# Reordering of the recurrent-gate edge matmuls on TensorE and of the matching gate evacuation order on ScalarE

A Trainium2 kernel in raw Bass, reviewed for correctness before it was run.

## The reference

~~~python
import jax
import jax.numpy as jnp
from jax import lax
import numpy as np
D_MODEL = 1024
BATCH = 1
SEQ = 256
DEPTH = 2
DEC_BATCH = 8
DEC_SEQ = 8
PAST_LEN = 1024
PAGE_SIZE = 128
N_META = 16
N_HEADS = 16
N_KV_HEADS = 2
HEAD_DIM = D_MODEL // N_HEADS
GROUP = N_HEADS // N_KV_HEADS
ATT_W = N_HEADS * HEAD_DIM
KV_W = N_KV_HEADS * HEAD_DIM
WINDOW = 128
BLOCK = 128
ATT_SCALE = HEAD_DIM ** -0.5
REC_W = 5 * D_MODEL // 4
REC_BLOCKS = 16
REC_BW = REC_W // REC_BLOCKS
CONV_W = 4
LRU_C = 8.0
D_FF = 3 * D_MODEL
N_EXPERTS = 8
TOP_K = 2
EXPERT_FF = 3 * D_MODEL // 2
N_DENSE = (DEPTH + 1) // 2
N_MOE = DEPTH // 2
IN_SIZES = (ATT_W, KV_W, KV_W, REC_W, REC_W, D_MODEL, D_MODEL)
IN_W = sum(IN_SIZES)
RMS_EPS = 1e-6
kernel_name = 'hybrid_swa_sink_rglru_moe_step'
def rmsnorm(x, g):
    xf = x.astype(jnp.float32)
    y = xf * lax.rsqrt(jnp.mean(xf * xf, axis=-1, keepdims=True) + RMS_EPS)
    return (y * g.astype(jnp.float32)).astype(x.dtype)
def swiglu(h, w_gate, w_up, w_down):
    return (jax.nn.silu(h @ w_gate) * (h @ w_up)) @ w_down
def moe_ffn(h, w_router, b_router, w_gate, w_up, w_down):
    logits = (h @ w_router).astype(jnp.float32) + b_router.astype(jnp.float32)
    top_v, top_i = lax.top_k(logits, TOP_K)
    top_w = jax.nn.softmax(top_v, axis=-1)
    combine = jnp.sum(jax.nn.one_hot(top_i, N_EXPERTS, dtype=jnp.float32) * top_w[..., None], axis=-2)
    out = jnp.zeros_like(h)
    for e in range(N_EXPERTS):
        out = out + combine[..., e:e + 1].astype(h.dtype) * swiglu(h, w_gate[e], w_up[e], w_down[e])
    return out
def sink_softmax(s, mask, sinks):
    s = jnp.where(mask, s, -jnp.inf)
    sk = sinks[:, :, None, None]
    m = jnp.maximum(jnp.max(s, axis=-1, keepdims=True), sk)
    p = jnp.exp(s - m)
    return p / (jnp.sum(p, axis=-1, keepdims=True) + jnp.exp(sk - m))
def banded_window_attention(q, k, v, sinks):
    b, l = q.shape[0], q.shape[1]
    pad = (-l) % BLOCK
    lp = l + pad
    nb = lp // BLOCK
    def to_blocks(t, *tail):
        return jnp.pad(t, ((0, 0), (pad, 0), (0, 0), (0, 0))).reshape(b, nb, BLOCK, *tail)
    qb = to_blocks(q, N_KV_HEADS, GROUP, HEAD_DIM)
    kb = to_blocks(k, N_KV_HEADS, HEAD_DIM)
    vb = to_blocks(v, N_KV_HEADS, HEAD_DIM)
    def with_prev(t):
        prev = jnp.concatenate([jnp.zeros_like(t[:, :1]), t[:, :-1]], axis=1)
        return jnp.concatenate([prev, t], axis=2)
    kk = with_prev(kb)
    vv = with_prev(vb)
    qpos = jnp.arange(lp).reshape(nb, BLOCK) - pad
    kpos = qpos[:, :1] - BLOCK + jnp.arange(2 * BLOCK)[None, :]
    d = qpos[:, :, None] - kpos[:, None, :]
    mask = (kpos[:, None, :] >= 0) & (d >= 0) & (d <= WINDOW)
    s = jnp.einsum('bnqkgd,bnskd->bnkgqs', qb, kk, preferred_element_type=jnp.float32) * ATT_SCALE
    p = sink_softmax(s, mask[:, None, None], sinks.reshape(N_KV_HEADS, GROUP).astype(jnp.float32))
    o = jnp.einsum('bnkgqs,bnskd->bnqkgd', p.astype(vv.dtype), vv)
    o = o.reshape(b, lp, ATT_W)[:, pad:]
    return o, k[:, -WINDOW:], v[:, -WINDOW:]
def cached_window_attention(q, k, v, cache_k, cache_v, sinks):
    b, s_new = q.shape[0], q.shape[1]
    kk = jnp.concatenate([cache_k.astype(k.dtype), k], axis=1)
    vv = jnp.concatenate([cache_v.astype(v.dtype), v], axis=1)
    qpos = PAST_LEN + jnp.arange(s_new)
    kpos = PAST_LEN - WINDOW + jnp.arange(WINDOW + s_new)
    d = qpos[:, None] - kpos[None, :]
    mask = (d >= 0) & (d <= WINDOW)
    qg = q.reshape(b, s_new, N_KV_HEADS, GROUP, HEAD_DIM)
    s = jnp.einsum('bqkgd,bskd->bkgqs', qg, kk, preferred_element_type=jnp.float32) * ATT_SCALE
    p = sink_softmax(s, mask, sinks.reshape(N_KV_HEADS, GROUP).astype(jnp.float32))
    o = jnp.einsum('bkgqs,bskd->bqkgd', p.astype(vv.dtype), vv).reshape(b, s_new, ATT_W)
    return o, kk[:, -WINDOW:], vv[:, -WINDOW:]
def rglru_branch(xr, conv_prev, h_prev, pos, w_conv, b_conv, w_a, b_a, w_i, b_i, lam):
    b, l = xr.shape[0], xr.shape[1]
    xp = jnp.concatenate([conv_prev.astype(xr.dtype), xr], axis=1)
    xc = b_conv
    for j in range(CONV_W):
        xc = xc + xp[:, j:j + l] * w_conv[j]
    xb = xc.reshape(b, l, REC_BLOCKS, REC_BW)
    gate_a = jnp.einsum('blnc,ncd->blnd', xb, w_a).reshape(b, l, REC_W) + b_a
    gate_x = jnp.einsum('blnc,ncd->blnd', xb, w_i).reshape(b, l, REC_W) + b_i
    r = jax.nn.sigmoid(gate_a.astype(jnp.float32))
    i = jax.nn.sigmoid(gate_x.astype(jnp.float32))
    log_a = -LRU_C * r * jax.nn.softplus(-lam.astype(jnp.float32))
    a = jnp.exp(log_a)
    mult = jnp.where((pos == 0)[None, :, None], 1.0, jnp.sqrt(-jnp.expm1(2.0 * log_a)))
    bt = mult * i * xc.astype(jnp.float32)
    bt = bt.at[:, 0].add(a[:, 0] * h_prev.astype(jnp.float32))
    def combine(left, right):
        a_l, b_l = left
        a_r, b_r = right
        return a_l * a_r, a_r * b_l + b_r
    _, h = lax.associative_scan(combine, (a, bt), axis=1)
    h = h.astype(xr.dtype)
    return h, h[:, -1], xp[:, -(CONV_W - 1):]
def mixer_block(x, pos, attend, conv_prev, h_prev, p, l):
    b, n = x.shape[0], x.shape[1]
    hn = rmsnorm(x, p['ln_mix'][l])
    z = hn @ p['w_in'][l]
    offs = np.cumsum(IN_SIZES)[:-1].tolist()
    q, k, v, xr, yr, ga, gr = jnp.split(z, offs, axis=-1)
    q = q.reshape(b, n, N_HEADS, HEAD_DIM)
    k = k.reshape(b, n, N_KV_HEADS, HEAD_DIM)
    v = v.reshape(b, n, N_KV_HEADS, HEAD_DIM)
    att, k_state, v_state = attend(l, q, k, v, p['attn_sinks'][l])
    rec, h_last, conv_state = rglru_branch(
        xr, conv_prev, h_prev, pos, p['w_conv'][l], p['b_conv'][l], p['w_rg_a'][l], p['b_rg_a'][l],
        p['w_rg_i'][l], p['b_rg_i'][l], p['rg_lambda'][l])
    rec = rec * jax.nn.gelu(yr)
    merged = jax.nn.sigmoid(ga) * (att @ p['w_att_proj'][l]) + jax.nn.sigmoid(gr) * (rec @ p['w_rec_proj'][l])
    return x + merged @ p['w_out'][l], k_state, v_state, conv_state, h_last
def run_trunk(x, pos, attend, conv_prev, h_prev, p):
    ks, vs, cs, hs = [], [], [], []
    for l in range(DEPTH):
        x, k_s, v_s, c_s, h_s = mixer_block(x, pos, attend, conv_prev[l], h_prev[l], p, l)
        hf = rmsnorm(x, p['ln_ffn'][l])
        j = l // 2
        if l % 2 == 0:
            x = x + swiglu(hf, p['w_ffn_gate'][j], p['w_ffn_up'][j], p['w_ffn_down'][j])
        else:
            x = x + moe_ffn(hf, p['w_router'][j], p['b_router'][j], p['w_exp_gate'][j],
                            p['w_exp_up'][j], p['w_exp_down'][j])
        ks.append(k_s)
        vs.append(v_s)
        cs.append(c_s)
        hs.append(h_s)
    return rmsnorm(x, p['ln_final']), jnp.stack(ks), jnp.stack(vs), jnp.stack(cs), jnp.stack(hs)
def setup_inputs(seed: int = 0) -> dict:
    key = jax.random.key(seed)
    ks = jax.random.split(key, 40)
    f32 = jnp.float32
    def nrm(k, shape, scale):
        return jax.random.normal(k, shape, f32) * scale
    a0 = jax.random.uniform(ks[30], (DEPTH, REC_W), f32, minval=0.9, maxval=0.999)
    s0 = a0 ** (1.0 / LRU_C)
    return {
        'x_prompt': nrm(ks[0], (BATCH, SEQ, D_MODEL), 1.0),
        'x_sample': nrm(ks[1], (DEC_BATCH, DEC_SEQ, D_MODEL), 1.0),
        'cache_k': nrm(ks[2], (DEPTH, DEC_BATCH, WINDOW, N_KV_HEADS, HEAD_DIM), 1.0),
        'cache_v': nrm(ks[3], (DEPTH, DEC_BATCH, WINDOW, N_KV_HEADS, HEAD_DIM), 1.0),
        'state_conv': nrm(ks[4], (DEPTH, DEC_BATCH, CONV_W - 1, REC_W), 1.0),
        'state_rglru': nrm(ks[5], (DEPTH, DEC_BATCH, REC_W), 0.5),
        'meta_tokens': nrm(ks[6], (N_META, D_MODEL), 1.0),
        'ln_mix': 1.0 + nrm(ks[7], (DEPTH, D_MODEL), 0.02),
        'w_in': nrm(ks[8], (DEPTH, D_MODEL, IN_W), D_MODEL ** -0.5),
        'attn_sinks': nrm(ks[9], (DEPTH, N_HEADS), 0.5),
        'w_conv': nrm(ks[10], (DEPTH, CONV_W, REC_W), CONV_W ** -0.5),
        'b_conv': nrm(ks[11], (DEPTH, REC_W), 0.01),
        'w_rg_a': nrm(ks[12], (DEPTH, REC_BLOCKS, REC_BW, REC_BW), REC_BW ** -0.5),
        'b_rg_a': nrm(ks[13], (DEPTH, REC_W), 0.01),
        'w_rg_i': nrm(ks[14], (DEPTH, REC_BLOCKS, REC_BW, REC_BW), REC_BW ** -0.5),
        'b_rg_i': nrm(ks[15], (DEPTH, REC_W), 0.01),
        'rg_lambda': jnp.log(s0) - jnp.log1p(-s0),
        'w_att_proj': nrm(ks[16], (DEPTH, ATT_W, D_MODEL), ATT_W ** -0.5),
        'w_rec_proj': nrm(ks[17], (DEPTH, REC_W, D_MODEL), REC_W ** -0.5),
        'w_out': nrm(ks[18], (DEPTH, D_MODEL, D_MODEL), D_MODEL ** -0.5),
        'ln_ffn': 1.0 + nrm(ks[19], (DEPTH, D_MODEL), 0.02),
        'w_ffn_gate': nrm(ks[20], (N_DENSE, D_MODEL, D_FF), D_MODEL ** -0.5),
        'w_ffn_up': nrm(ks[21], (N_DENSE, D_MODEL, D_FF), D_MODEL ** -0.5),
        'w_ffn_down': nrm(ks[22], (N_DENSE, D_FF, D_MODEL), D_FF ** -0.5),
        'w_router': nrm(ks[23], (N_MOE, D_MODEL, N_EXPERTS), D_MODEL ** -0.5),
        'b_router': nrm(ks[24], (N_MOE, N_EXPERTS), 0.01),
        'w_exp_gate': nrm(ks[25], (N_MOE, N_EXPERTS, D_MODEL, EXPERT_FF), D_MODEL ** -0.5),
        'w_exp_up': nrm(ks[26], (N_MOE, N_EXPERTS, D_MODEL, EXPERT_FF), D_MODEL ** -0.5),
        'w_exp_down': nrm(ks[27], (N_MOE, N_EXPERTS, EXPERT_FF, D_MODEL), EXPERT_FF ** -0.5),
        'ln_final': 1.0 + nrm(ks[28], (D_MODEL,), 0.02),
    }
def reference(x_prompt, x_sample, cache_k, cache_v, state_conv, state_rglru, meta_tokens, ln_mix, w_in,
              attn_sinks, w_conv, b_conv, w_rg_a, b_rg_a, w_rg_i, b_rg_i, rg_lambda, w_att_proj, w_rec_proj,
              w_out, ln_ffn, w_ffn_gate, w_ffn_up, w_ffn_down, w_router, b_router, w_exp_gate, w_exp_up,
              w_exp_down, ln_final):
    p = dict(ln_mix=ln_mix, w_in=w_in, attn_sinks=attn_sinks, w_conv=w_conv, b_conv=b_conv, w_rg_a=w_rg_a,
             b_rg_a=b_rg_a, w_rg_i=w_rg_i, b_rg_i=b_rg_i, rg_lambda=rg_lambda, w_att_proj=w_att_proj,
             w_rec_proj=w_rec_proj, w_out=w_out, ln_ffn=ln_ffn, w_ffn_gate=w_ffn_gate, w_ffn_up=w_ffn_up,
             w_ffn_down=w_ffn_down, w_router=w_router, b_router=b_router, w_exp_gate=w_exp_gate,
             w_exp_up=w_exp_up, w_exp_down=w_exp_down, ln_final=ln_final)
    bp = x_prompt.shape[0]
    meta = jnp.broadcast_to(meta_tokens.astype(x_prompt.dtype)[None], (bp, N_META, D_MODEL))
    xp = jnp.concatenate([meta, x_prompt], axis=1)
    pos_p = jnp.arange(xp.shape[1])
    conv0 = jnp.zeros((DEPTH, bp, CONV_W - 1, REC_W), x_prompt.dtype)
    h0 = jnp.zeros((DEPTH, bp, REC_W), x_prompt.dtype)
    def attend_prompt(l, q, k, v, sinks):
        return banded_window_attention(q, k, v, sinks)
    y_p, new_k_prompt, new_v_prompt, new_conv_prompt, new_h_prompt = run_trunk(
        xp, pos_p, attend_prompt, conv0, h0, p)
    y_prompt = y_p[:, N_META:]
    pos_s = PAST_LEN + jnp.arange(x_sample.shape[1])
    def attend_sample(l, q, k, v, sinks):
        return cached_window_attention(q, k, v, cache_k[l], cache_v[l], sinks)
    y_sample, new_k_sample, new_v_sample, new_conv_sample, new_h_sample = run_trunk(
        x_sample, pos_s, attend_sample, state_conv, state_rglru, p)
    return (y_prompt, y_sample, new_k_prompt, new_v_prompt, new_conv_prompt, new_h_prompt,
            new_k_sample, new_v_sample, new_conv_sample, new_h_sample)
_drawn_inputs = setup_inputs
def setup_inputs(seed=0):
    import zlib
    import numpy as np
    out = dict(_drawn_inputs(seed))
    spreads = {}
    factors = {'attn_sinks': 4.426, 'b_rg_a': 6.026, 'b_rg_i': 8.0, 'ln_final': 2.727}
    for name, (base, spread) in spreads.items():
        noise = np.random.default_rng([zlib.crc32(name.encode()), seed]).standard_normal(out[name].shape)
        drawn = base * np.exp(spread * noise) if base else spread * noise
        out[name] = jnp.asarray(drawn.astype(out[name].dtype))
    for name, factor in factors.items():
        out[name] = (out[name] * factor).astype(out[name].dtype)
    return out
~~~

## The kernel before

This version passed the check below.

Parts that the change does not touch are left out, as marked.

~~~python
from contextlib import ExitStack
import numpy as np
import concourse.bass as bass
from concourse import mybir
F32 = mybir.dt.float32
F32R = mybir.dt.float32r
I32 = mybir.dt.int32
U32 = mybir.dt.uint32
ALU = mybir.AluOpType
ACT = mybir.ActivationFunctionType
AX = mybir.AxisListType.X
P = 128
D = 1024
KD = D // P
META, SEQ, SB, SS = 16, 256, 8, 8
TP = META + SEQ
TS = SB * SS
T = TP + TS
WIN = 128
HD = 64
REC = 1280
KR = REC // P
CW = 4
EP = CW - 1 + SS
EXT = CW - 1 + TP + SB * EP
FF = 3072
KF = FF // P
EFF = 1536
NE = 8
SLOTS = 128
EPS = 1e-6
BASE_ADDR = 16512
NT, TR = 3, T // 3
CH = 8 * P
N_IN = 46
N_G, N_A, N_R, N_O = 8, 8, 10, 8
N_Q, N_MG = 20, 16
C_I, N_I = N_Q - 2, N_MG + 2
N_U = 12
C_G = N_Q + N_MG
C_Y = C_G + N_G
C_A = C_Y + KR
C_R = C_A + N_A
C_O = C_R + N_R
K1 = 6
N_OWN_Y = 5
OWN_GELU = 7
A_BANK = [2, 6, 7, 3, 0, 1, 2, 6]
A_SCANS = {0: (4, 5), 1: (6, 7), 2: (8, 9)}
A_RECT = {0: (2, 3), 1: (4,), 2: (5,), 3: (6, 7), 4: (8,), 5: (9,)}
REC_AT = {3: (0, 1), 4: (2, 3, 4), 5: (5, 6), 6: (7, 8, 9)}
N_MIX = N_IN + N_G + N_A + N_R + N_O
N_FFN = 3 * KF
N_EXP = 36
N_MOE = NE * N_EXP
BASE = [0, N_MIX + N_FFN]
RING = 4
C_SIDE = C_G + 4
N_BANKS = 6
MRING, MSPLIT, LEAD = 18, 8, 7
N_OWN = 2
N_NEXT = 4
NR = 6
N_WARM = (9, 6, 3, 2)
SC_BANK = [0, 1, 4, 5, 6, 7, 2, 3]
TOK_BANK = [2, 3, 4, 5, 6, 2]
DUMP = T
OUT = slice(META, T)
QUARTER = (T - META) // 4
# ... lines 70 to 75 left out
ATT_UNITS = [("A", 0), ("A", 1), ("B", 0), ("B", 1), ("A", 2), ("A", 3)] + [("B", u) for u in range(2, 8)] +\
    [("C", 0)] + [("D", u) for u in range(4)]
NU = len(ATT_UNITS)
SERIES = 4
N_BLOCKS = (NU - 1) // SERIES + 1
N_PT = 7
CONVS_AHEAD = {14: (0,), 15: (1,), 17: (2,)}
CONVS_FIRST = {1: (3,), 2: (4, 5), 3: (6,), 4: (8,)}
CONVS_LAST = {3: (7,), 4: (9,)}
ATT_W = {"A": 128, "B": 256, "C": 144, "D": 136}
ATT_N = {"A": 4, "B": 2, "C": 2, "D": 2}
SINK0 = {"A": 0, "B": 16, "C": 32, "D": 34}
def place(u):
    return (u - 1) % SERIES if u else 0
def score_bank(u, g):
    return 2 + 2 * (place(u) // 2) + g
def turn_bank(u):
    return 2 + place(u) if u else 6
def out_bank(u):
    return 6 + place(u) // 2
def beside(u):
    return u + 1 - place(u) % 2 if u else 0
def units(b):
    return range(max(SERIES * b - SERIES + 1, 0), min(SERIES * b + 1, NU))
def block_chunks(b):
    return range(SERIES * b, min(SERIES * b + SERIES, N_I))
CONST_SIZES = [("ident", 128), ("ones", 128), ("mA", 256), ("mB", 256), ("mC", 144), ("mD", 136),
               ("tri", 128), ("iota", 128), ("rank", 24), ("valid", 24)]
PAR_SIZES = [("ln_mix", 8), ("ln_ffn", 8), ("w_conv", 40), ("b_conv", 10), ("b_a", 10), ("b_i", 10),
             ("lam", 10), ("sinks", 36)]
def offsets(sizes):
    out, at = {}, 0
    for name, n in sizes:
        out[name] = (at, at + n)
        at += n
    return out, at
CONST, N_CONST = offsets(CONST_SIZES)
PAR, N_PAR = offsets(PAR_SIZES)
GATE_IN = [[0, 1], [0, 1, 2], [1, 2, 3], [2, 3, 4], [3, 4]]
GATE_SLOT = {(i, k): n for part in ((0, 1, 2), (3, 4)) for n, (i, k) in enumerate((i, k) for i in part for k in GATE_IN[i])}
GATE_ORDER = ((0, 4, 1, 2, 3), (0, 1, 2, 3, 4))
STATE_IN = KR * (SB * 3 + SB)
STATE_OUT = KR * (3 + SB * 3 + 1 + SB)
def build_step(nc, w_mix, w_ffn, w_moe, x_in, consts_in, par_in, misc_in, state_in, kc_in, vc_in,
               o_y, o_kp, o_vp, o_ks, o_vs, o_state):
    with ExitStack() as ctx:
        slab = ctx.enter_context(nc.sbuf_tensor("slab", [P, 212800 // 4], F32))
        base = BASE_ADDR
        used = {}
        def at(name, shape, dt, off):
            n = int(np.prod(shape[1:])) * 4
            assert off + n <= 212800, (name, off + n)
            used[name] = (off, off + n)
            return nc.alloc_sbuf_tensor_at(name, shape, dt, offset=base + off)
        x = at("x", [P, KD, T], F32, 0)
        raw_at = [10752 + 4096 * i for i in range(RING)] + [114368]
        raw = [at(f"raw{i}", [P, CH], F32, a) for i, a in enumerate(raw_at)]
        wlo = [at(f"wlo{i}", [P, 8, P], F32R, a) for i, a in enumerate(raw_at)]
        whi = [at(f"whi{i}", [P, 8, P], F32R, 27136 + 4096 * i if i < RING else 118464) for i in range(RING + 1)]
        xnh = at("xnh", [P, KD, T], F32R, 43520)
        xnl = at("xnl", [P, KD, T], F32R, 54272)
        atth = at("atth", [P, KD, T], F32R, 156736)
        attl = at("attl", [P, KD, T], F32R, 65024)
        qkx = at("qkx", [P, 20, T], F32, 65024)
        gates = at("gates", [P, 16, T], F32, 92864)
        yr = at("yr", [P, KR, T], F32, 114368)
        R_, E_, XC_, I_ = 127808, 142208, 156736, 171136
        rg = at("rg", [P, KR, T], F32, R_)
        h_in = at("h_in", [P, KR, SB], F32, R_ + 4 * KR * T)
        ext = at("ext", [P, KR, EXT], F32, E_)
        xc = at("xc", [P, KR, T], F32, XC_)
        ig = at("ig", [P, KR, T], F32, I_)
        xch = at("xch", [P, KR, T], F32R, 78464)
        xcl = at("xcl", [P, KR, T], F32R, E_)
        vnew = at("vnew", [P, SB, P], F32, I_)
        sp = [at(f"sp{i}", [P, 512], F32, I_ + 4096 + 2048 * i) for i in range(SERIES)]
        pt = [at(f"pt{i}", [P, 4, P], F32, R_ + 2048 * i) for i in range(N_PT)]
        asq = at("asq", [P, KR, T], F32, E_)
        mul = at("mul", [P, KR, T], F32, 78464)
        hs = at("hs", [P, KR, T], F32, E_)
# ... lines 156 to 197 left out
        tok_d = nc.dram_tensor("tok_d", [T + SLOTS, D], F32)
        ysum_d = nc.dram_tensor("ysum_d", [T + SLOTS, D], F32)
# ... lines 200 to 237 left out
        ps = [ctx.enter_context(nc.psum_tensor(f"ps{i}", [P, 512], F32)) for i in range(8)]
        def sem(name):
            return ctx.enter_context(nc.semaphore(name))
# ... lines 241 to 243 left out
        mraw_loaded = [sem(f"mraw_loaded{i}") for i in range(MRING)]
        hi_done, lo_done, pe_chunk = sem("hi_done"), sem("lo_done"), sem("pe_chunk")
        raw_half, second_half, hi_half, lo_half = sem("raw_half"), sem("second_half"), sem("hi_half"), sem("lo_half")
        mhi_done, mlo_done, mpe_chunk = sem("mhi_done"), sem("mlo_done"), sem("mpe_chunk")
# ... lines 248 to 273 left out
        tok_written, zero_set, zero_done = sem("tok_written"), sem("zero_set"), sem("zero_done")
        edges_mm, whole_mm = sem("edges_mm"), sem("whole_mm")
        logits_mm = sem("logits_mm")
        rms3_done = sem("rms3_done")
# ... lines 278 to 322 left out
        def _(sy):
# ... lines 324 to 332 left out
            def stream(src, c0, first, n):
                with sy.Fori(0, (n - first) // 4) as i:
                    for j in range(4):
                        c = c0 + first + j
                        sy.wait_ge(pe_chunk, i * 4 + (c + 1 - RING))
                        sy.dma_start(raw[slot(c)][:, :], src[i * 4 + (first + j)]).then_inc(raw_loaded[slot(c)], 16)
            def mix(l, first, n):
# ... lines 340 to 342 left out
                for j in range(C_SIDE + 1, C_SIDE + 8):
                    sy.wait_ge(pe_chunk, c0 + j - RING + (j > C_SIDE + RING))
                    sy.dma_start(raw[slot(c0 + j)][:, :], w_mix[l, j]).then_inc(raw_loaded[slot(c0 + j)], 16)
                stream(w_mix[l], c0, C_SIDE + 8, n)
# ... lines 347 to 352 left out
            mix(1, 0, N_MIX - RING)
            sy.wait_ge(pe_chunk, BASE[1] + C_O)
            sy.wait_ge(mg_split, 2 * KD)
            for j in range(MRING):
                if j in (4, 6, 8, 10):
                    c = N_MIX - RING + j // 2 - 2
                    sy.wait_ge(pe_chunk, BASE[1] + c + 1 - RING)
                    sy.dma_start(raw[slot(BASE[1] + c)][:, :], w_mix[1, c]).then_inc(raw_loaded[slot(BASE[1] + c)], 16)
                sy.dma_start(mraw[j][:, :], w_moe[j]).then_inc(mraw_loaded[j], 16)
# ... lines 362 to 375 left out
        def _(pool):
# ... lines 377 to 384 left out
            for l in range(2):
# ... lines 386 to 402 left out
                pool.tensor_copy(seqs(ext)[:, :, :, 0:3], stin[:, 0:240].rearrange("p (k b j) -> p k b j", k=KR, b=SB))\
                    .then_inc(ext_history, 1)
                pool.wait_ge(pe_chunk, BASE[l] + N_U)
                if l == 0:
                    pool.wait_ge(zero_set, 1)
# ... lines 408 to 495 left out
        def _(act):
# ... lines 497 to 543 left out
            for l in range(2):
                c0, u0 = BASE[l], NU * l
                root(2 * l)
                def project(m0, n, tile0):
                    with act.Fori(0, n // 4) as i:
                        for j in range(4):
                            c = c0 + m0 + j
                            hi(c + 2, i, 4)
                            act.wait_ge(pe_chunk, i * 4 + (c + 1))
                            copy(qkx[:, bass.ds(i * 4 + (tile0 + j), 1), kept(l)], ps[c % 2][:, kept(l)]).then_inc(z_evac, 1)
                def exps(u):
# ... lines 555 to 598 left out
                for t in (4, 5):
                    c = c0 + 12 + t
                    hi(c + 2)
                    if t == 4:
                        exps(0)
                    act.wait_ge(pe_chunk, c + 1)
                    copy(qkx[:, t, kept(l)], ps[c % 2][:, kept(l)]).then_inc(z_evac, 1)
                def evict(s):
                    c = c0 + C_I + s
                    act.wait_ge(pe_chunk, c + 1)
                    if s >= 2:
                        copy(gates[:, s - 2, kept(l)], ps[c % 2][:, kept(l)]).then_inc(z_evac, 1)
                    else:
                        copy(qkx[:, 6 + s, kept(l)], ps[c % 2][:, kept(l)]).then_inc(z_evac, 1)
                for b in range(N_BLOCKS):
                    c = c0 + C_I + SERIES * b
                    if b:
                        evict(SERIES * b - 1)
                    for u in units(b):
                        pt_copy(u)
                    if b:
                        for u in units(b - 1):
                            out(u)
                    hi(c + 2)
                    for n, u in enumerate(units(b + 1)):
                        if n == 2:
                            evict(SERIES * b)
                            hi(c + 3)
                        exps(u)
                    if b == N_BLOCKS - 1:
                        evict(SERIES * b)
                        hi(c + 3)
                    for s in block_chunks(b)[1:-1]:
                        hi(c0 + C_I + s + 3)
                        evict(s)
                evict(N_I - 1)
                for u in units(N_BLOCKS - 1):
                    out(u)
                act.wait_ge(z_evac, N_IN * l + N_Q + N_MG)
                def merge_gates(j):
                    nc.scalar.activation(gates[:, 2 * j:2 * j + 2, kept(l)], gates[:, 2 * j:2 * j + 2, kept(l)], ACT.Sigmoid).then_inc(gates_ready, 1)
                for pair in range(N_G // 2):
                    half, gate = pair // 2, pair % 2
                    dst, bias = (ig, "b_i") if gate else (rg, "b_a")
                    merge_gates(2 * pair)
                    if pair == 1:
                        act.wait_ge(kv_out_done, 16 * 5 * (l + 1))
                    duo, c = N_G // 4 * l + half, c0 + C_G + 2 * pair
                    for i in GATE_ORDER[gate]:
                        t = 5 * half + i
                        if gate == 0 and i in (0, 4, 1):
                            act.wait_ge(edges_mm, 7 * duo + {0: 1, 4: 3, 1: 5}[i])
                        elif gate == 0 and i == 2:
                            act.wait_ge(pe_chunk, c + 2)
                        elif gate and i in (0, 1, 3):
                            act.wait_ge(whole_mm, 3 * duo + {0: 1, 1: 2, 3: 3}[i])
                        elif gate:
                            act.wait_ge(pe_chunk, c + {2: 1, 4: 2}[i])
                        nc.scalar.activation(dst[:, t, :], gate_bank(pair, i)[:, 0:T], ACT.Sigmoid,
                                             bias=p_(l, bias)[:, t:t + 1]).then_inc(gate_evac, 1)
                    merge_gates(2 * pair + 1)
                act.wait_ge(c_ready, 2)
                act.wait_ge(gate_evac, 20 * (l + 1))
                def factors(t):
                    k = KR * l + t
                    nc.scalar.activation(asq[:, t, :], rg[:, t, :], ACT.Exp, scale=c2[:, k:k + 1])
                    nc.scalar.activation(mul[:, t, :], rg[:, t, :], ACT.Tanh, scale=cm[:, k:k + 1])
                    ins = nc.scalar.activation(rg[:, t, :], rg[:, t, :], ACT.Exp, scale=c1[:, k:k + 1])
                    if t % 2:
                        ins.then_inc(lru_pair, 1)
                def gelu(a, b):
                    act.wait_ge(z_evac, N_IN * l + N_Q + N_MG + b)
                    nc.scalar.activation(yr[:, a:b, kept(l)], yr[:, a:b, kept(l)], ACT.Gelu_apprx_tanh).then_inc(yr_ready, 1)
                def gelu_out(t):
                    act.wait_ge(pe_chunk, c0 + C_Y + t + 1)
                    nc.scalar.activation(yr[:, t, kept(l)], ps[t % 4][:, kept(l)], ACT.Gelu_apprx_tanh).then_inc(z_evac, 1)
                def mult(a, b):
                    act.wait_ge(m2_done, 5 * l + b // 2)
                    nc.scalar.activation(mul[:, a:b, :], mul[:, a:b, :], ACT.Sqrt).then_inc(m_sqrt, 1)
                def att_high(half):
                    part = slice(4 * half, 4 * half + 4)
                    copy(atth[:, part, kept(l)], qkx[:, part, kept(l)]).then_inc(att_hi, 1)
                for pair in range(KR // 2):
                    factors(2 * pair)
                    factors(2 * pair + 1)
                    if pair == 0:
                        act.wait_ge(xc_used, 2 * l + 2)
                    if pair < 2:
                        att_high(pair)
                    if pair == 3:
                        act.wait_ge(lo_done, c0 + C_Y + 2 + N_OWN_Y)
# ... lines 690 to 832 left out
        def _(ve):
# ... lines 834 to 868 left out
            def softplus(part):
                a, b = PAR["lam"]
                lam = par[:, :, a:b]
                two = lambda t: t[:, :].rearrange("p (l k) -> p l k", l=2)
                if part == 0:
                    v.scalar_tensor_tensor(out=two(sp_e), in0=lam, scalar=-1.0, in1=lam, op0=ALU.mult, op1=ALU.max).then_inc(c_ready, 1)
                    step(v.tensor_scalar(two(sp_q), lam, -1.0, 0.0, ALU.mult, ALU.max))
                    a, b = PAR["sinks"]
                    negated = nsink[:, :].rearrange("p (l k) -> p l k", l=2)
# ... lines 878 to 942 left out
            for l in range(2):
                c0, u0 = BASE[l], NU * l
                for j in range(N_U):
# ... lines 946 to 950 left out
                    if j == 0:
                        reciprocal(2 * l)
                    ve.wait_ge(pe_chunk, c0 + j + 1)
                    v.tensor_tensor(qkx[:, 8 + j, :], ps[j % N_BANKS][:, 0:T], rstd[:, :], ALU.mult).then_inc(z_evac, 1)
                    if j < KD:
# ... lines 956 to 967 left out
                def conv(t):
# ... lines 969 to 971 left out
                    for j in range(CW):
                        for n, (taken, out) in enumerate(lines_in):
                            if j == 0:
                                ins = v.tensor_scalar(out, taken(0), w[:, t:t + 1], p_(l, "b_conv")[:, t:t + 1], ALU.mult, ALU.add)
                            else:
                                ve.wait_ge(dve_step, done[n])
                                ins = v.scalar_tensor_tensor(out=out, in0=taken(j), scalar=w[:, KR * j + t:KR * j + t + 1], in1=out,
                                                             op0=ALU.mult, op1=ALU.add)
# ... lines 980 to 1079 left out
                for t in range(OWN_GELU):
                    if t < N_OWN_Y:
                        hi_lo(c0 + C_Y + t + 2)
                    else:
                        lo(c0 + C_Y + t + 2)
                    ve.wait_ge(pe_chunk, c0 + C_Y + t + 1)
                    v.tensor_copy(yr[:, t, kept(l)], ps[t % 4][:, kept(l)]).then_inc(z_evac, 1)
                    if 1 <= t <= 5:
# ... lines 1088 to 1115 left out
                def att_post(m):
                    ve.wait_ge(pe_chunk, c0 + C_A + m + 1)
                    if m == 0:
                        ve.wait_ge(gates_ready, KD * (l + 1))
# ... lines 1120 to 1136 left out
                for j in range(N_R):
# ... lines 1138 to 1143 left out
                    if done:
                        ve.wait_ge(pe_chunk, c + 1)
                        ins = v.tensor_tensor(gates[:, KD + m, kept(l)], ps[4 + m % 2][:, kept(l)], gates[:, KD + m, kept(l)], ALU.mult)
                        ins.then_inc(rp_post, 1)
# ... lines 1148 to 1152 left out
                for m in range(KD):
                    c = c0 + C_O + m
                    lo(c + 2)
                    ve.wait_ge(pe_chunk, c + 1)
                    v.tensor_tensor(x[:, m, kept(l)], ps[m % 2][:, kept(l)], x[:, m, kept(l)], ALU.add).then_inc(x_added, 1)
                    if l == 0:
# ... lines 1159 to 1171 left out
                if l == 0:
                    one_numbers()
                    f0 = N_MIX
                    def gate_scaled(m, i=0):
                        q = m % 2
                        ve.wait_ge(pe_chunk, i * 4 + (f0 + 2 * m + 1))
                        if m >= 2:
                            ve.wait_ge(ffn_silu, i * 2 + (m - 1))
                        v.tensor_tensor(gt[q][:, :], ps[2 * q][:, 0:T], rstd[:, :], ALU.mult).then_inc(ffn_g, 1)
                    def hidden(m, i=0):
                        q = m % 2
                        ve.wait_ge(pe_chunk, i * 4 + (f0 + 2 * m + 2))
                        v.tensor_tensor(ut[:, :], ps[2 * q + 1][:, 0:T], rstd[:, :], ALU.mult).then_inc(ffn_u, 1)
                        ve.wait_ge(ffn_silu, i * 2 + (m + 1))
# ... lines 1186 to 1210 left out
                    for m in range(KD):
# ... lines 1212 to 1214 left out
                        lo(c + 2)
                        ve.wait_ge(pe_chunk, c + 1)
                        v.tensor_tensor(x[:, m, :], ps[4 + m % 2][:, 0:T], x[:, m, :], ALU.add).then_inc(x_added, 1)
                        low(2, m)
# ... lines 1219 to 1354 left out
        def _(pe):
            mm = nc.tensor.matmul
            def three(out, wh, wl, xh, xl, start, stop):
                mm(out, wh, xh, start=start, stop=False)
                mm(out, wh, xl, start=False, stop=False)
                return mm(out, wl, xh, start=False, stop=stop)
            def sum_squares(n):
                pe.wait_ge(acc_done, (KD - 1) * (n + 1))
                mm(ps[7][:, 0:T], ones, acc[:, :], start=True, stop=True).then_inc(sumsq_done, 1)
            def chunk(c, out, xh, xl, i=0, step_=0, start=True, stop=True, ready=None, count=0, sums=None, between=None):
                if c > 1:
                    pe.wait_ge(lo_done, i * step_ + (c + 1))
                for k in range(8):
# ... lines 1368 to 1375 left out
                    if between is not None and k == 5:
                        between()
                ins.then_inc(pe_chunk, 1)
            def first_chunk():
                for k in range(8):
# ... lines 1381 to 1383 left out
                    ins = mm(ps[0][:, 0:T], raw[0][:, P * k:P * k + P], x[:, k, :], start=k == 0, stop=k == 7)
                ins.then_inc(pe_chunk, 1)
            pe.wait_ge(zero_set, 1)
            for n in range(N_WARM[0]):
                mm(ps[7][:, 0:P], zero[:, :], zero[:, :], start=True, stop=True)
            for l in range(2):
                c0, u0 = BASE[l], NU * l
# ... lines 1391 to 1413 left out
                def scores(u):
# ... lines 1415 to 1431 left out
                    for i in range(2):
                        for g in range(2):
# ... lines 1434 to 1436 left out
                            if kind == "A":
                                ins = mm(bank[:, 128 * i:128 * i + 128], qkx[r, 2 * k + i, 0:128], qkx[r, 8, 0:128], start=True, stop=True)
                            elif kind == "D":
                                b = 2 * k + i
                                ins = mm(bank[64 * i:64 * i + 64, 0:ATT_W["D"]], qt[r, 128 + 64 * b:192 + 64 * b], kc[r, b, :], start=True, stop=True)
                            elif i == 0 and kind == "B":
                                ins = mm(bank[:, 0:256], qkx[r, k, 128:256], qkx[r, 8, 0:256], start=True, stop=True)
                            elif i == 0:
                                ins = mm(bank[:, 0:144], qt[r, 0:128], qkx[r, 8, 128:TP], start=True, stop=True)
                    ins.then_inc(s_mm, 1)
                scores(0)
# ... lines 1448 to 1468 left out
                def values(u):
# ... lines 1470 to 1477 left out
                    for i in range(2):
                        for g in range(2):
                            r = slice(64 * g, 64 * g + 64)
                            if kind == "A":
                                ins = mm(o[r, 128 * i:128 * i + 128], vp[:, 0, r], pt[q][:, 2 * g + i, :], start=True, stop=True)
                            elif kind == "B":
                                ins = mm(o[r, 0:128], vp[:, i, r], pt[q][:, 2 * g + i, :], start=i == 0, stop=i == 1)
                            elif kind == "C":
                                ins = mm(o[r, 0:128], vp[:, 1 + i, r], pt[q][:, 2 * i + g, :], start=i == 0, stop=i == 1)
                        if kind == "D":
                            b = 2 * k + i
                            half = slice(64 * i, 64 * i + 64)
                            for g in range(2):
                                r = slice(64 * g, 64 * g + 64)
                                mm(o[r, half], vc[:, b, r], pt[q][:, g, half], start=True, stop=False)
                            for g in range(2):
                                r = slice(64 * g, 64 * g + 64)
                                ins = mm(o[r, half], vnew[:, b, r], pt[q][:, 2 + g, half], start=False, stop=True)
                    ins.then_inc(pv_mm, 1)
                for b in range(N_BLOCKS):
# ... lines 1498 to 1504 left out
                    for u in units(b + 1):
                        scores(u)
                    for s in block_chunks(b):
                        pe.wait_ge(z_evac, N_IN * l + C_I + s - 1)
                        chunk(c0 + C_I + s, ps[s % 2][:, kept(l)], xnh[:, :, kept(l)], xnl[:, :, kept(l)])
                for u in units(N_BLOCKS - 1):
                    values(u)
                def gate_in(pair, c, i, k, half, start=False, stop=False):
                    tile = GATE_SLOT[i, k]
                    return three(gate_bank(pair, i)[:, 0:T], whi[slot(c)][:, tile, :], wlo[slot(c)][:, tile, :], xch[:, 5 * half + k, :],
                                 xcl[:, 5 * half + k, :], start, stop)
                def gate_edges(pair, low, high, half):
                    for n in range(3):
                        for rows, (c, i, k, start, stop) in ((slice(0, 64), low), (slice(64, P), high)):
                            tile, t = GATE_SLOT[i, k], 5 * half + k
                            w, xin = (wlo if n == 2 else whi)[slot(c)], xcl if n == 1 else xch
                            ins = mm(gate_bank(pair, i)[:, 0:T], w[rows, tile, :], xin[rows, t, :], start=start and n == 0, stop=stop and n == 2)
                    return ins
                def bank_free(pair, i):
                    last = 5 * pair + i - 8
                    if last >= 0:
                        pe.wait_ge(gate_evac, 20 * l + 5 * (last // 5) + GATE_ORDER[last // 5 % 2].index(last % 5) + 1)
                    elif pair and i == 0:
                        pe.wait_ge(o_evac, NU * (l + 1))
                    elif pair:
                        pe.wait_ge(z_evac, N_IN * l + N_Q + N_MG)
                    elif i == 4:
                        pe.wait_ge(o_evac, NU * (l + 1) - 2)
                for half in range(2):
                    one, two = 2 * half, 2 * half + 1
                    c, d = c0 + C_G + 2 * one, c0 + C_G + 2 * two
                    done = 7 * (2 * l + half)
                    for i in range(5):
                        if i in (0, 3):
                            pe.wait_ge(lo_done, c + 1 + i // 3)
                        pe.wait_ge(xc_split, KR * l + 5 * half + i + 1)
                        bank_free(one, i)
                        gate_in(one, c + i // 3, i, i, half, start=True)
                    gate_edges(one, (c, 0, 1, False, True), (c, 1, 0, False, False), half).then_inc(edges_mm, 1)
                    pe.wait_ge(lo_done, d + 1)
                    bank_free(two, 0)
                    bank_free(two, 1)
                    gate_edges(two, (d, 0, 1, True, False), (d, 1, 0, True, False), half).then_inc(edges_mm, 1)
                    gate_edges(one, (c + 1, 3, 4, False, False), (c + 1, 4, 3, False, True), half).then_inc(edges_mm, 1)
                    pe.wait_ge(edges_mm, done + 2)
                    bank_free(two, 2)
                    gate_edges(two, (d, 1, 2, False, False), (d, 2, 1, True, False), half).then_inc(edges_mm, 1)
                    pe.wait_ge(edges_mm, done + 1)
                    gate_edges(one, (c, 1, 2, False, True), (c, 2, 1, False, False), half).then_inc(edges_mm, 1)
                    pe.wait_ge(lo_done, d + 2)
                    pe.wait_ge(edges_mm, done + 4)
                    bank_free(two, 3)
                    gate_edges(two, (d, 2, 3, False, False), (d + 1, 3, 2, True, False), half).then_inc(edges_mm, 1)
                    pe.wait_ge(edges_mm, done + 5)
                    gate_edges(one, (c, 2, 3, False, True), (c + 1, 3, 2, False, True), half).then_inc(pe_chunk, 2)
                    pe.wait_ge(edges_mm, done + 6)
                    bank_free(two, 4)
                    gate_edges(two, (d + 1, 3, 4, False, False), (d + 1, 4, 3, True, False), half).then_inc(edges_mm, 1)
                    for i in range(5):
                        if i == 3:
                            pe.wait_ge(edges_mm, done + 7)
                        ins = gate_in(two, d + i // 3, i, i, half, stop=True)
                        ins.then_inc(*((pe_chunk, 1) if i in (2, 4) else (whole_mm, 1)))
                for m in range(KR):
                    if m in (1, 2):
                        pe.wait_ge(gate_evac, 20 * l + (16 if m == 1 else 20))
                    pe.wait_ge(z_evac, N_IN * l + N_Q + N_MG + (m - 1 if m < 2 else max(m - 3, 0)))
                    chunk(c0 + C_Y + m, ps[m % 4][:, kept(l)], xnh[:, :, kept(l)], xnl[:, :, kept(l)])
                for m in range(N_A):
                    if m in (0, 3, 4, 5):
                        pe.wait_ge(z_evac, N_IN * (l + 1) + {0: -3, 3: -2, 4: -1, 5: 0}[m])
                    elif m >= 6:
                        pe.wait_ge(ap_post, KD * l + m - 5)
                    chunk(c0 + C_A + m, ps[A_BANK[m]][:, kept(l)], atth[:, :, kept(l)], attl[:, :, kept(l)], ready=None if m else att_lo, count=KD * l)
                for n in range(KD * KR):
                    m, k, c = n // KR, n % KR, c0 + C_R + n // 8
                    if n % 8 == 0:
                        pe.wait_ge(lo_done, c + 1)
                    if k == 0 and m >= 2:
                        pe.wait_ge(rp_post, KD * l + m - 1)
                    if m == 0:
                        pe.wait_ge(rec_split, KR * l + k + 1)
                    ins = three(ps[4 + m % 2][:, kept(l)], whi[slot(c)][:, n % 8, :], wlo[slot(c)][:, n % 8, :], rech[:, k, kept(l)],
                                recl[:, k, kept(l)], k == 0, k == KR - 1)
                    if n % 8 == 7:
                        ins.then_inc(pe_chunk, 1)
                def by_tokens(features, weights, stop=False):
                    for t in range(NT):
                        ins = mm(ps[7][0:TR, 9 * t:9 * t + 9], features[:, TR * t:TR * t + TR], weights, start=False, stop=stop and t == NT - 1)
                    return ins
                def products(k):
                    if k == 0:
                        mm(ps[7][0:TR, 0:9 * NT], zero[:, 0:TR], zero[:, 0:9 * NT], start=True, stop=False)
                    pe.wait_ge(x_added, 16 + k + 1)
                    by_tokens(x[:, k, :], wr9[:, k, :])
                def feature_rows(k):
                    if k == 4:
                        pe.wait_ge(tok_a, 1)
                    pe.wait_ge(xg_done, k + 1)
                    for t in range(NT):
# ... lines 1605 to 1610 left out
                for m in range(N_O):
                    if m >= 2:
                        pe.wait_ge(x_added, 16 * l + m - 1)
                    if l == 1 and m == 0:
                        pe.wait_ge(router_set, 2)
                        mm(ps[6][:, 0:1], const("tri"), ones[:, 0:1], start=True, stop=True).then_inc(iota_mm, 1)
                    chunk(c0 + C_O + m, ps[m % 2][:, kept(l)], mgh[:, :, kept(l)], mgl[:, :, kept(l)], ready=None if m else mg_split, count=KD * l,
                          between=earlier_squares if l == 1 and m == N_O - 1 else None)
# ... lines 1619 to 1651 left out
            pe.wait_ge(sq_done, KD * 4)
            by_tokens(ssq[(KD - 1) % 2][:, :], e9[:, :], stop=True).then_inc(logits_mm, 1)
            def keep_clock(count):
                for n in range(count):
                    mm(ps[1][:, :], onesr[:, :], mwhi[0][:, n % 2, :], start=True, stop=True)
            pe.wait_ge(x_added, 3 * KD)
            keep_clock(N_WARM[1])
# ... lines 1659 to 1661 left out
            pe.wait_ge(mask_ready, 1)
            mm(ps[4][0:TR, 0:24], trir[0:TR, 0:TR], msk[0:TR, 0:24], start=True, stop=False)
            mm(ps[4][0:TR, 8:24], onesr[0:TR, 0:TR], msk[0:TR, 0:16], start=False, stop=False)
            mm(ps[4][0:TR, 16:24], onesr[0:TR, 0:TR], msk[0:TR, 0:8], start=False, stop=True).then_inc(pos_mm, 1)
            for s in range(NT):
                ins = mm(ps[0][0:TR, 0:8], onesr[0:TR, 0:TR], msk[0:TR, NE * s:NE * s + NE], start=s == 0, stop=s == NT - 1)
# ... lines 1668 to 1688 left out
            def expert(e, r):
                c0 = e * N_EXP
                def passes(j, lhs_h, lhs_l, out, n, start, stop, low_rows=None):
                    hi, lo = mwhi[(c0 + j) % MSPLIT], mwlo[(c0 + j) % MRING]
                    mm(out, lhs_h, hi[:, n, :], start=start, stop=False)
                    mm(out, lhs_h, lo[:, n, :], start=False, stop=False)
                    if low_rows is not None:
                        pe.wait_ge(xe_lo, low_rows)
                    return mm(out, lhs_l, hi[:, n, :], start=False, stop=stop)
                def into(j0, bank):
                    h, l = xeh[e % 2], xel[e % 2]
# ... lines 1700 to 1735 left out
                def down_by_halves(j0):
                    b = (3 * e + 2) % 2
                    pe.wait_ge(ht_lo, r * (3 * NE) + (3 * e + 3))
                    for h in range(2):
                        for d in range(4):
                            pe.wait_ge(mlo_done, r * N_MOE + (c0 + j0 + d + 1))
                            ins = passes(j0 + d, hth[b][:, d, :], htl[b][:, d, :], ps[2 + h][:, :], h, False, d == 3)
                            if h:
                                ins.then_inc(mpe_chunk, 1)
# ... lines 1745 to 1798 left out
                if last:
# ... lines 1800 to 1804 left out
                    for m in range(4):
                        out = ps[SC_BANK[m]][:, OUT]
                        mm(out, yeh[:, P * m:P * m + P], selt[:, OUT], start=True, stop=False)
                        mm(out, yel[:, P * m:P * m + P], selt[:, OUT], start=False, stop=True).then_inc(sc_mm, 1)
                    pe.wait_ge(ye_hi, r * 2 + 2)
                    for m in range(4, KD):
                        mm(ps[SC_BANK[m]][:, OUT], ys[:, P * m:P * m + P], selt[:, OUT].bitcast(F32), start=True, stop=True)\
                            .then_inc(sc_mm, 1)
                else:
# ... lines 1814 to 1830 left out
def kernel(**inputs):
# ... lines 1832 to 1886 left out
    consts = np.concatenate([
        np.eye(P), np.ones((P, P)), np.tile(m_a, (1, 2)), mask(p, 256), mask(p % 16, 144), mask(p % 8, 136),
        (p < np.arange(P)[None, :]) * 1.0, np.broadcast_to(np.arange(SLOTS), (P, SLOTS)),
        np.broadcast_to(np.tile(NE - np.arange(NE), 3), (P, 24)),
# ... lines 1891 to 1902 left out
    misc = np.concatenate([cols(f["ln_final"]), f["w_router"][0].reshape(KD, P, NE).transpose(1, 0, 2).reshape(P, -1),
                           np.broadcast_to(np.tile(f["b_router"][0], 3), (P, 24))], axis=1)
# ... lines 1905 to 1915 left out
    args = [nc.dram_tensor(k, a.shape, F32, kind="ExternalInput").ap() for k, a in arrays.items()]
    args += [nc.dram_tensor(k, s, F32, kind="ExternalOutput").ap() for k, s in outs.items()]
# ... lines 1918 to 1931 left out
~~~

## The change

The change reorders the half-array edge products of the two RG-LRU gates. All of gate `one`'s edges come as early as possible, so ScalarE can start its sigmoids and release PSUM banks sooner. Edges that share a bank are spread apart, so TensorE's self-waits on `edges_mm` rarely stall. `GATE_ORDER`, the ScalarE thresholds and the start flags of gate `two` are renumbered to match.

~~~diff
--- before.py
+++ after.py
@@ -112,9 +112,9 @@
 CONST, N_CONST = offsets(CONST_SIZES)
 PAR, N_PAR = offsets(PAR_SIZES)
 GATE_IN = [[0, 1], [0, 1, 2], [1, 2, 3], [2, 3, 4], [3, 4]]
 GATE_SLOT = {(i, k): n for part in ((0, 1, 2), (3, 4)) for n, (i, k) in enumerate((i, k) for i in part for k in GATE_IN[i])}
-GATE_ORDER = ((0, 4, 1, 2, 3), (0, 1, 2, 3, 4))
+GATE_ORDER = ((0, 1, 4, 2, 3), (0, 1, 2, 3, 4))
 STATE_IN = KR * (SB * 3 + SB)
 STATE_OUT = KR * (3 + SB * 3 + 1 + SB)
 def build_step(nc, w_mix, w_ffn, w_moe, x_in, consts_in, par_in, misc_in, state_in, kc_in, vc_in,
                o_y, o_kp, o_vp, o_ks, o_vs, o_state):
@@ -646,9 +646,9 @@
                     duo, c = N_G // 4 * l + half, c0 + C_G + 2 * pair
                     for i in GATE_ORDER[gate]:
                         t = 5 * half + i
                         if gate == 0 and i in (0, 4, 1):
-                            act.wait_ge(edges_mm, 7 * duo + {0: 1, 4: 3, 1: 5}[i])
+                            act.wait_ge(edges_mm, 7 * duo + {0: 1, 4: 2, 1: 3}[i])
                         elif gate == 0 and i == 2:
                             act.wait_ge(pe_chunk, c + 2)
                         elif gate and i in (0, 1, 3):
                             act.wait_ge(whole_mm, 3 * duo + {0: 1, 1: 2, 3: 3}[i])
@@ -1540,30 +1540,29 @@
                         pe.wait_ge(xc_split, KR * l + 5 * half + i + 1)
                         bank_free(one, i)
                         gate_in(one, c + i // 3, i, i, half, start=True)
                     gate_edges(one, (c, 0, 1, False, True), (c, 1, 0, False, False), half).then_inc(edges_mm, 1)
+                    gate_edges(one, (c + 1, 3, 4, False, False), (c + 1, 4, 3, False, True), half).then_inc(edges_mm, 1)
+                    pe.wait_ge(edges_mm, done + 1)
+                    gate_edges(one, (c, 1, 2, False, True), (c, 2, 1, False, False), half).then_inc(edges_mm, 1)
                     pe.wait_ge(lo_done, d + 1)
                     bank_free(two, 0)
                     bank_free(two, 1)
-                    gate_edges(two, (d, 0, 1, True, False), (d, 1, 0, True, False), half).then_inc(edges_mm, 1)
-                    gate_edges(one, (c + 1, 3, 4, False, False), (c + 1, 4, 3, False, True), half).then_inc(edges_mm, 1)
-                    pe.wait_ge(edges_mm, done + 2)
                     bank_free(two, 2)
-                    gate_edges(two, (d, 1, 2, False, False), (d, 2, 1, True, False), half).then_inc(edges_mm, 1)
-                    pe.wait_ge(edges_mm, done + 1)
-                    gate_edges(one, (c, 1, 2, False, True), (c, 2, 1, False, False), half).then_inc(edges_mm, 1)
+                    gate_edges(two, (d, 1, 2, True, False), (d, 2, 1, True, False), half).then_inc(edges_mm, 1)
+                    pe.wait_ge(edges_mm, done + 3)
+                    gate_edges(one, (c, 2, 3, False, True), (c + 1, 3, 2, False, True), half).then_inc(pe_chunk, 2)
                     pe.wait_ge(lo_done, d + 2)
+                    bank_free(two, 3)
+                    bank_free(two, 4)
+                    gate_edges(two, (d + 1, 3, 4, True, False), (d + 1, 4, 3, True, False), half).then_inc(edges_mm, 1)
                     pe.wait_ge(edges_mm, done + 4)
-                    bank_free(two, 3)
-                    gate_edges(two, (d, 2, 3, False, False), (d + 1, 3, 2, True, False), half).then_inc(edges_mm, 1)
+                    gate_edges(two, (d, 0, 1, True, False), (d, 1, 0, False, False), half).then_inc(edges_mm, 1)
                     pe.wait_ge(edges_mm, done + 5)
-                    gate_edges(one, (c, 2, 3, False, True), (c + 1, 3, 2, False, True), half).then_inc(pe_chunk, 2)
-                    pe.wait_ge(edges_mm, done + 6)
-                    bank_free(two, 4)
-                    gate_edges(two, (d + 1, 3, 4, False, False), (d + 1, 4, 3, True, False), half).then_inc(edges_mm, 1)
+                    gate_edges(two, (d, 2, 3, False, False), (d + 1, 3, 2, False, False), half).then_inc(edges_mm, 1)
                     for i in range(5):
-                        if i == 3:
-                            pe.wait_ge(edges_mm, done + 7)
+                        if i in (0, 2):
+                            pe.wait_ge(edges_mm, done + (7 if i else 6))
                         ins = gate_in(two, d + i // 3, i, i, half, stop=True)
                         ins.then_inc(*((pe_chunk, 1) if i in (2, 4) else (whole_mm, 1)))
                 for m in range(KR):
                     if m in (1, 2):
~~~

## The check

The check is the build for the chip, then a run in the instruction-level simulator with its race detector on. The run must end, and the outputs must be finite and agree with the reference within bounds. The ways it can end:

A. it passes
B. a data race: two accesses to the same memory (SBUF, PSUM or DRAM) that nothing orders, a PSUM bank conflict among them
C. a semaphore race: a wait that different increments can meet, or an increment or clear that is not ordered with a wait and can change what the wait sees
D. deadlock or hang: instructions wait on each other for ever, whether the build finds the cycle, the simulator stops, or the run times out
E. NaN or inf turns up in an output or on the way
F. wrong values: finite, but they differ from the reference by more than the check allows
G. a read of memory that was never written or still holds another tile's data, or an access out of bounds
H. the build refuses the kernel: no space, an operand or instruction that the hardware rules do not allow, or a check of the builder such as low-precision accumulation
I. the chip stops the program with an error

## The review, before the run

**Count of `edges_mm`.** The new PE order gives one 0/1 = 1, one 3/4 = 2, one 1/2 = 3, two 1/2 = 4, two 3/4 = 5, two 0/1 = 6, two 2/3 = 7. That is still seven per half, so `done = 7 * (2 * l + half)` and `7 * duo` agree. ScalarE waits `{0: 1, 4: 2, 1: 3}`: tile 0 is complete after edge 1, tile 4 after 2, tile 1 after 3. Tiles 2 and 3 follow `pe_chunk >= c + 2`. `whole_mm` and `pe_chunk` totals are unchanged.

**Row-half conflicts inside PE.** The rows 0:64 and 64:128 matmuls may overlap, so a bank that changes halves needs a wait.
- one,1: high in edge 1, low in edge 3, after `done + 1`.
- one,2 and one,3: closed after `done + 3`.
- two,1: low in 4, high in 6, after `done + 4`.
- two,2 and two,3: edge 7 comes after `done + 5`.
- The full-row closers wait for `done + 6` (tiles 0, 1) and `done + 7` (tiles 2 to 4).

All are covered. Full-row followed by half-row without a wait already existed in the passing version.

**Start flags.** Each bank of gate `two` gets exactly one start: 1 and 2 in edge 4, 3 and 4 in edge 5, 0 in edge 6. The second touches carry `False`. `stop` sits on the last write of each bank.

**Weights.** Slot choices `c`, `c + 1`, `d`, `d + 1` match `GATE_SLOT`. `lo_done` d+1 and d+2 precede first use. `pe_chunk` +2 follows the last use of `c` and `c + 1`.

**Deadlock.** `bank_free(two, 3)` and `bank_free(two, 4)` need tiles 0 and 1 of gate `one`. Their edges 1 and 3 are already issued, and ScalarE takes those two first. `bank_free(two, 2)` in half 1 needs evacuation 10, all of whose matmuls were issued in half 0. No cycle.

**Bank reuse after the gates.** This place deserves the least trust. `gate_bank` is not shown, but the waits pin it down. The reuse distance is 8. Index 4 waits for the bank-6 outputs, index 5 for bank 7, and indices 6 and 7 for the projection banks 0 and 1. So index n = 5·pair + i lies in `ps[(n + 2) % 8]`. The check on `C_Y` agrees: m = 1 writes `ps[1]`, last held by n = 15, whose evacuation is number 16, exactly `16 if m == 1`.

Chunk m = 0 writes `ps[0]`, last held by n = 14, which is pair 2, tile 4. The loop gives m = 0 no `gate_evac` wait (`if m in (1, 2)`), and its `z_evac` threshold of N_Q + N_MG − 1 predates the gates. The only protection is the last `bank_free(two, 4)` of half 1. There `last = 11`, which is pair 2, tile 1.

- Before: order (0, 4, 1, 2, 3) gives tile 1 position 3, so PE waited for `gate_evac >= 20l + 13`. Tile 4 was number 12, so it was covered.
- After: order (0, 1, 4, 2, 3) gives tile 1 number 12 and tile 4 number 13. PE waits for 12 only.

ScalarE's sigmoid read of `ps[0][:, 0:T]` for pair 2, tile 4 is therefore no longer ordered before the m = 0 chunk's writes to `ps[0][:, kept(l)]`.

The visible remaining waits do not help. `edges_mm` is PE's own, and `lo_done` for chunk `C_Y` comes from the weight split. That chunk is loaded once `pe_chunk` reaches `C_G + 4`, at the end of half 0, so it does not depend on evacuation 13. A hidden DVE wait on `gate_evac` before that split could close the gap, but the explicit 16 at m = 1 suggests the split implies no such thing.

In time the read probably finishes first, since three edge groups and fifteen full matmuls intervene. Values would then stay right, but a detector that goes by semaphore order should report the PE write against the ScalarE read. The Trainium skill's PSUM page also states that the hardware does not arbitrate two engines in one bank and quadrant.

**Numerics.** Only the order of accumulation changes.

Chances: A 17%, B 74%, C 2%, D 2%, E 1%, F 2%, G 1%, H 0.5%, I 0.5%.

Forecast: B.

## The result

The version failed with a data race.

~~~text
PsumBankConflict: PSUM bank conflict (core 0): PE WRITE(ps0) and the earlier Activation READ(ps0) both use PSUM bank 0, partitions 0-31, and nothing orders them: the earlier instruction is Activation instruction #210 and engine PE is only synchronized with Activation instructions through #209. Two engines may not access one 2048-byte PSUM bank within the same 32-partition quadrant at the same time, reads included and whether or not their bytes overlap (here partitions 0-127 on Activation and 0-127 on PE): the bank is one single-ported RAM per partition and the hardware does not arbitrate. On trn2 the NEFF runs to completion and NRT reports TRAINIUM_NC_ERROR_TYPE_PSUM_COLLISION (NRT_EXEC_COMPLETED_WITH_ERR, code 1004), a colliding read can return corrupted data and a colliding Activation or DVE write is mostly dropped; measured for every pairing of a PE write, an Activation read or write and a DVE read or write in one block, clean across quadrants and across banks. Order the two with a semaphore wait, or put them on different banks. (neuron-cc's scheduler fences such pairs, in a pass concourse does not run; Tile serializes the accesses to each PSUM bank.)
Prior Instruction I-1541 : ACT Activation wait:S[edges_mm]>=9 out=[dt.float32@rg_72_set+3024:[[3360, 128], [1, 336]]] in=[dt.float32@ps0_set:[[512, 128], [1, 336]], dt.float32@par_189_set+75:[[264, 128], [1, 1]], 1, 0] func=ActivationFunctionType.Sigmoid  update:S[gate_evac]++1
Current Instruction I-9435 :  PE Matmult wait:S[lo_done]>=45 out=[dt.float32@ps0_set:[[512, 128], [1, 336]]] in=[dt.float32r@xnh_65_set:[[2688, 128], [1, 336]], dt.float32r@whi3_63_set:[[1024, 128], [1, 128]]] start_tensor_calc=True stop_tensor_calc=False tile_size=(128, 128) tile_position=(0, 0) 
~~~

## The repair

A later version passed the same check. Against the failing version:

~~~diff
--- before.py
+++ after.py
@@ -1559,20 +1559,20 @@
                     gate_edges(two, (d, 0, 1, True, False), (d, 1, 0, False, False), half).then_inc(edges_mm, 1)
                     pe.wait_ge(edges_mm, done + 5)
                     gate_edges(two, (d, 2, 3, False, False), (d + 1, 3, 2, False, False), half).then_inc(edges_mm, 1)
                     for i in range(5):
                         if i in (0, 2):
                             pe.wait_ge(edges_mm, done + (7 if i else 6))
                         ins = gate_in(two, d + i // 3, i, i, half, stop=True)
                         ins.then_inc(*((pe_chunk, 1) if i in (2, 4) else (whole_mm, 1)))
                 for m in range(KR):
-                    if m in (1, 2):
-                        pe.wait_ge(gate_evac, 20 * l + (16 if m == 1 else 20))
+                    if m < 3:
+                        pe.wait_ge(gate_evac, 20 * l + (13, 16, 20)[m])
                     pe.wait_ge(z_evac, N_IN * l + N_Q + N_MG + (m - 1 if m < 2 else max(m - 3, 0)))
                     chunk(c0 + C_Y + m, ps[m % 4][:, kept(l)], xnh[:, :, kept(l)], xnl[:, :, kept(l)])
                 for m in range(N_A):
                     if m in (0, 3, 4, 5):
                         pe.wait_ge(z_evac, N_IN * (l + 1) + {0: -3, 3: -2, 4: -1, 5: 0}[m])
                     elif m >= 6:
                         pe.wait_ge(ap_post, KD * l + m - 5)
                     chunk(c0 + C_A + m, ps[A_BANK[m]][:, kept(l)], atth[:, :, kept(l)], attl[:, :, kept(l)], ready=None if m else att_lo, count=KD * l)
                 for n in range(KD * KR):
~~~

## Why

**The lines.** Recurrent-gate outputs cycle through eight PSUM banks. Index n = 5·pair + i, and the waits imply bank `ps[(n + 2) % 8]`. Index 14, which is pair 2 tile 4, therefore lies in `ps[0]`. The next user of `ps[0]` is the first `C_Y` chunk, m = 0, through `ps[m % 4]`.

In the failing version the `C_Y` loop waits on `gate_evac` only `if m in (1, 2)`. For m = 0 the `z_evac` threshold is N_IN·l + N_Q + N_MG − 1, which is reached before ScalarE's first gate sigmoid. So m = 0 had no wait of its own on ScalarE's read of `ps[0]`.

Before the change an unrelated wait covered it. The last `bank_free(two, 4)` of half 1 has `last = 5 * 3 + 4 - 8 = 11`, which is pair 2 tile 1. Its threshold is `20 * l + 10 + GATE_ORDER[0].index(1) + 1`.

- With (0, 4, 1, 2, 3) the threshold is 20l + 13, and tile 4 is evacuation 12. It is covered.
- With (0, 1, 4, 2, 3) the threshold is 20l + 12, and tile 4 is evacuation 13. It is not covered.

The other `bank_free` thresholds of that pair are lower: for i = 0 to 3 they reach at most 20l + 11.

**The message.** The prior instruction writes `rg` at offset 3024 = 9 · 336, so t = 9, which is half 1 tile 4. It waits for `edges_mm >= 9 = 7 * 1 + 2`, so duo = 1, and with half 1 that is layer 0. The current instruction waits for `lo_done >= 45`, so c = 44 = C_Y = 36 + 8, and m = 0 of layer 0.

The tool says PE is synchronized with Activation through #209 while the reader is #210. This fits tile 1 being evacuation 12 and tile 4 the next one. It also shows that no left-out wait, such as one behind the weight split that raises `lo_done`, closed the gap.

**The repair.** The condition becomes `if m < 3` and the threshold becomes `20 * l + (13, 16, 20)[m]`. The values 16 and 20 for m = 1 and m = 2 are the old ones, so only the 13 for m = 0 is new.

In the new order tile 4 of pair 2 is number 10 + 2 + 1 = 13. PE now waits until that sigmoid has completed before it writes `ps[0]`. This is a real semaphore order on the consumer's completion, so it cures the race rather than silencing the check. It adds no cycle: PE has already waited for evacuation 12, and tile 4, the next one, waits for edge group 2 of its half, which PE issued much earlier.

The tuple form that replaces the conditional expression has no effect of its own. The reordered edges, the new start flags, the `{0: 1, 4: 2, 1: 3}` thresholds and the new `GATE_ORDER` all remain in the version that passed. The check accepts them as a set. The new `GATE_ORDER` is also what removed the accidental cover.

**Not settled.** The run stopped at layer 0. The same arithmetic leaves layer 1 open in the failing version (not run). `gate_bank` is not printed, so the bank formula is inferred from the waits. The tool's `ps0` confirms it for index 14.

## On a chip

It can do harm: the Trainium skill's PSUM page says two engines in one bank and quadrant are not arbitrated, the run ends with status 1004, and a colliding read mostly gets wrong data. In the usual timing the sigmoid probably finishes first, since PE issues three edge groups and fifteen full matmuls after its last `gate_evac` wait before that chunk. That margin is inferred from the code, nothing enforces it, and it was not measured on a chip.

## The review in hindsight

The review named the fault exactly: the letter, the bank, both instructions and the lost cover. The deciding step went beyond the edited block. It asked who next writes each gate bank, found "The loop gives m = 0 no `gate_evac` wait", and then recomputed the one remaining wait under both orders: "Tile 4 was number 12" against a threshold of 13 before, "PE waits for 12 only" after.

Reconstructing `gate_bank` from the other waits, and checking the formula against the explicit 16 at m = 1, made this possible although the function is not shown. The review also tested the `lo_done` path for a hidden order. It reasoned that the chunk's load waits for `pe_chunk` at the end of half 0 and so does not depend on evacuation 13. The tool's "only synchronized with Activation instructions through #209" confirms that no hidden wait covered the read.

Its clearances of the edge counts, start flags and ScalarE thresholds hold as well, because the version that passed keeps all of them.

## What to carry to other kernels

When the order in which a consumer drains a set of buffers changes, recompute every wait on its counter, including those of code that uses the same buffers later. A counter value stands for "all items up to here in this order", so a wait for one item may have been covering another by position alone. For each PSUM bank, find the next writer after the edited block and name the wait that covers the last read. If that wait was written for a different bank, give the writer its own.
